# A change to a kernel

A Trainium2 kernel in raw Bass. Each change is traced through the code before it is run; then its result is given, and at the end why.

## The inputs

From the reference program:

~~~python
D_MODEL = 2048
BATCH = 1
SEQ = 256
DEPTH = 1
PLE_DIM = 256
CHUNK = 128
SGU_GROUPS = 8
SGU_GROUP_DIM = 128
SGU_WIDTH = SGU_GROUPS * SGU_GROUP_DIM
SB_HEADS = 8
SB_HEAD_DIM = 128
SB_WIDTH = SB_HEADS * SB_HEAD_DIM
Q_BLOCK = 128
FFN_HIDDEN = ((8 * D_MODEL + 3 * 256 - 1) // (3 * 256)) * 256
EPS = 1e-6
IN_COLS = 2 * SGU_WIDTH + 3 * SB_WIDTH + 2 * D_MODEL
N_MEM = 256
D_MIX = D_MODEL
D_CONV = 3 * D_MIX // 8
D_POOL = 3 * D_MIX // 8
D_XATT = D_MIX // 4
CONV_HEAD_DIM = 128
CONV_HEADS = D_CONV // CONV_HEAD_DIM
CONV_WIDTH = 3
POOL_WINDOWS = (2, 4, 8, 16)
POOL_GROUPS = len(POOL_WINDOWS)
POOL_GROUP_DIM = D_POOL // POOL_GROUPS
XATT_HEADS = 4
XATT_HEAD_DIM = D_XATT // XATT_HEADS
D_FF = ((8 * D_MODEL // 3 + 255) // 256) * 256
FFN_CONV_WIDTH = 3
D_IN = 3 * D_CONV + D_POOL + D_XATT
_drawn_inputs = setup_inputs
def setup_inputs(seed=0):
    out = dict(first_inputs(seed))
    for name, value in second_inputs(seed + 1).items():
        if name != "x":
            out[name + "_2"] = value
    return out
def setup_inputs(seed=0):
    import zlib
    import numpy as np
    out = dict(_drawn_inputs(seed))
    spreads = {}
    factors = {'sgu_norm_g': 4.246,
     'q_norm_g': 6.023,
     'k_norm_g': 6.213,
     'ple_norm_g': 6.022,
     'g_mem_2': 8.0,
     'pool_scale_2': 8.798,
     'ffn_conv_b_2': 26.861,
     'g_ffn_2': 5.13}
    for name, (base, spread) in spreads.items():
        noise = np.random.default_rng([zlib.crc32(name.encode()), seed]).standard_normal(out[name].shape)
        drawn = base * np.exp(spread * noise) if base else spread * noise
        out[name] = __import__('jax').numpy.asarray(drawn.astype(out[name].dtype))
    for name, factor in factors.items():
        out[name] = (out[name] * factor).astype(out[name].dtype)
    return out
~~~

## The kernel

This version passes the check below. Parts that the changes do not touch are left out, as marked.

~~~python
from contextlib import ExitStack
import numpy as np
import concourse.bass as bass
from concourse import mybir
P = 128
T = 256
D = 2048
FF = 5632
KF = FF // P
# ... lines 10 to 16 stand in the diff
ACT = mybir.ActivationFunctionType
F32 = mybir.dt.float32
# ... lines 19 to 25 stand in the diff
COL = {}
for _name, _n in GAINS:
    COL[_name] = sum(n for _, n in GAINS[:len(COL)])
NCONST = sum(n for _, n in GAINS)
POOL_TILES = ((0, 0), (0, 1), (1, 0), (1, 1), (1, 2), (2, 1), (2, 2))
MIX_ORDER = (12, 14, 0, 6, 8, 10, 2, 4)
class Queue:
    def __init__(self, sem):
        self.sem = sem
# ... lines 35 to 37 left out
    def wait(self, tokens):
        for token in tokens:
            if token is None:
                continue
            if isinstance(token, list):
                self.wait(token)
                continue
            sem, value = token
            if self.waited.get(sem.name, 0) < value:
                self.waited[sem.name] = value
                self.ops.append(lambda e, s=sem, v=value: e.wait_ge(s, v))
    def do(self, fn, *tokens):
        self.wait(tokens)
        self.n += 1
        self.ops.append(lambda e: fn(e).then_inc(self.sem, 1))
        return (self.sem, self.n)
    def plain(self, fn, *tokens):
        self.wait(tokens)
        self.ops.append(fn)
# ... lines 57 to 59 left out
class Loads:
    def __init__(self, queue):
        self.queue = queue
        self.count = {}
    def load(self, sem, dst, src, *tokens):
        self.count[sem.name] = self.count.get(sem.name, 0) + 16
        self.queue.plain(lambda e: e.dma_start(dst, src).then_inc(sem, 16), *tokens)
        return (sem, self.count[sem.name])
class Parts:
    def __init__(self, hi, lo, n):
        self.hi = hi
        self.lo = lo
        self.ready = [None] * n
# ... lines 73 to 75 left out
        self.after = after
# ... lines 77 to 79 left out
def two_block_kernel(nc, t, out):
    with ExitStack() as ctx:
        def sem(name):
            return ctx.enter_context(nc.semaphore(name))
# ... lines 84 to 88 left out
        def view(name, shape, offset, dt=F32):
            return nc.alloc_sbuf_tensor_at(name, shape, dt, offset=offset)
        ps = ctx.enter_context(nc.psum_tensor("ps", [P, 8, 512], F32))
# ... lines 92 to 96 left out
        o_b = reserve(90112)
# ... lines 98 to 105 left out
        assert NCONST * 4 <= 2560 and place[0] <= nc.sbuf_usable_end
        raw = view("raw", [P, RAW, G], o_raw)
        wh = view("wh", [P, RING, G], o_wh, FR)
        wl = view("wl", [P, RING, G], o_wl, FR)
        X = view("X", [P, 2, D], o_x)
        cst = view("cst", [P, NCONST + 1], o_c)
        mats_r = view("mats", [P, 3, P], o_m, FR)
        mats = mats_r[:].bitcast(F32)
        stat = view("stat", [P, 64], o_r)
        part = view("part", [P, T], o_r + 2048)
        small = view("small", [P, 64], o_s)
        tmp = view("tmp", [P, 2048], o_t)
        ident = view("ident", [P, P], o_i)
        Y = view("Y", [P, 1024], o_y)
        Z = view("Z", [P, 1024], o_z)
        YQ = Y.rearrange("p (q g c j) -> p q g c j", q=4, g=2, c=4)
        ZT = Z.rearrange("p (a g c j) -> p c g a j", a=4, g=2, c=4)
        ZA = Z.rearrange("p (a e) -> p a e", a=4)
        TA = tmp[:, 0:1024]
        ST = TA.rearrange("p (b c) -> p b c", b=2)
        TB = tmp[:, 1024:2048]
        strict = mats[:, 2, :]
        SUMS = stat[:, 0:8].rearrange("p (b n) -> p b n", b=2)
        HS = stat[:, 8:16]
        HV = stat[:, 16:24]
        HW = stat[:, 24:32]
        HR = stat[:, 32:40]
        RT = small[:, 0:2]
        RTM = small[:, 2:4]
# ... lines 135 to 140 stand in the diff
        SW = small[:, 48:64]
        mx = small[:, 24:26]
        nb = small[:, 26:28]
        sums = small[:, 28:30]
        rinv = small[:, 30:32]
        def parts(name, off_hi, off_lo, n):
            return Parts(view(name + "_hi", [P, n, T], off_hi, FR), view(name + "_lo", [P, n, T], off_lo, FR), n)
        h1 = parts("h1", o_a, o_a + 16384, 16)
        x1g = parts("x1g", o_a, o_a + 16384, 16)
        x2g = parts("x2g", o_a, o_a + 16384, 16)
        x4g = parts("x4g", o_a, o_a + 16384, 16)
        K = 1024
        U = view("U", [P, 8, T], o_b)
        VS = view("VS", [P, 2, 1024], o_b + 8 * K)
# ... lines 155 to 161 stand in the diff
        mats_in = view("mats_in", [P, 3, P], o_b + 73 * K)
        tri = view("tri", [P, P], o_b + 72 * K)
        SG = view("SG", [P, 8, 2, 512], o_b)
        merged = parts("merged", o_b, o_b + 16 * K, 16)
        ya = parts("ya", o_b + 32 * K, o_b + 40 * K, 8)
        yb = parts("yb", o_b + 48 * K, o_b + 56 * K, 8)
        QN = view("QN", [P, 8, T], o_b + 64 * K)
        KN = view("KN", [P, 8, T], o_b + 72 * K)
        VA = view("VA", [P, 2, 1024], o_b + 80 * K)
        act1 = parts("act1", o_b, o_b + 44 * K, KF)
        act2 = parts("act2", o_b, o_b + 44 * K, KF)
        x3g = parts("x3g", o_b, o_b + 16 * K, 16)
        MR = view("MR", [P, 16, T], o_b + 32 * K)
        mix = parts("mix", o_b + 32 * K, o_b + 48 * K, 16)
        mg = parts("mg", o_b + 48 * K, o_b + 64 * K, 16)
        PR = view("PR", [P, 2, T], o_b + 80 * K)
        pp = parts("pp", o_b + 82 * K, o_b + 84 * K, 2)
        Z1 = view("Z1", [P, 10, T], o_b + 64 * K)
        KX = view("KX", [P, 4, T], o_a + 28 * K)
        VX = view("VX", [P, 2, 512], o_b + 80 * K)
        Z2 = view("Z2", [P, 12, T], o_a)
# ... lines 183 to 193 stand in the diff
        sp = Queue(sem("s_sp"))
        pe = Queue(sem("s_pe"))
        act = Queue(sem("s_act"))
# ... lines 197 to 203 stand in the diff
        granules = []
        todo = {}
        def at(step, fn):
            todo.setdefault(step, []).append(fn)
        def gemm_chunk(src, kind, operand, order, after=None, index=0, bank=None, between=()):
            chunk = Chunk(kind, after)
# ... lines 210 to 216 left out
            for i, k0 in enumerate(order):
                for fn in (f for j, f in between if j == i):
                    fn()
                granules.append((chunk, src[index, i], operand, k0, i == 0, i == len(order) - 1))
# ... lines 221 to 226 left out
        def banks(chunk):
            b = chunk.bank
            return ps[:, b, :], ps[:, b + 1, :]
        def fold(sq, first, *tokens):
            k = dve.do(lambda e: e.tensor_tensor(sq[:, 0:512], sq[:, 0:512], sq[:, 512:1024], ALU.add), *tokens)
            if first:
                return dve.do(lambda e: e.tensor_tensor(part[:], sq[:, 0:T], sq[:, T:2 * T], ALU.add), k,
                              part_tok.get("pe"), part_tok.get("inv"))
            k = dve.do(lambda e: e.tensor_tensor(sq[:, 0:T], sq[:, 0:T], sq[:, T:2 * T], ALU.add), k)
            return dve.do(lambda e: e.tensor_tensor(part[:], part[:], sq[:, 0:T], ALU.add), k)
        def norm_sum(p_tok, norm):
            for b in range(2):
                norm["sum"] = pe.do(lambda e, b=b: e.matmul(ps[:, 6, b:b + 1], part[:, b * P:(b + 1) * P],
                                                            one, start=True, stop=True), p_tok, bank_free[6])
            part_tok["pe"] = norm["sum"]
        def norm_end(step, norm):
            rt = norm["rt"]
            def root():
                v = dve.do(lambda e: e.tensor_scalar(vt, ps[:, 6, 0:2], 1.0 / D, EPS, ALU.mult, ALU.add), norm["sum"])
                bank_free[6] = v
                norm["v"] = act.do(lambda e: e.activation(rt, vt, ACT.Sqrt), v)
            def invert():
                norm["tok"] = inverse(rt, vt, wt, norm["v"])
                part_tok["inv"] = norm["tok"]
            at(step, root)
            at(step + 1, invert)
        def squares(n, tok, norm):
            for b in range(2):
                norm["sq"] = act.do(lambda e, b=b: e.activation(TB[:, 512 * b:512 * b + 512],
                                                                X[:, b, 512 * n:512 * n + 512], ACT.Square,
                                                                accum_out=SUMS[:, b, n:n + 1]),
                                    tok, part_tok.get("tb"))
            part_tok["tb"] = norm["sq"]
        def rows_root(norm):
            k = dve.do(lambda e: e.tensor_reduce(vt, SUMS, AX_X, ALU.add), norm["sq"])
            v = dve.do(lambda e: e.tensor_scalar(vt, vt, 1.0 / D, EPS, ALU.mult, ALU.add), k)
# ... lines 263 to 271 left out
        def spread(step, j, src, src_tok, gname, dest, free, norm, gap=4):
            got = {}
            def first():
                got["hi"] = []
                for c in range(4 * j, 4 * j + 4):
                    got["hi"].append(act.do(lambda e, c=c: e.activation(dest.hi[:, c, :], src[:, c, :], ACT.Copy,
                                                                        scale=gain(gname, c)), src_tok(), free()))
# ... lines 279 to 293 left out
        part_tok = {}
# ... lines 295 to 299 left out
        turned = {"n": 0, "y": [], "z": []}
        def turn(src, *tokens):
            n = turned["n"]
            turned["n"] += 1
            for b in range(2):
                done = dve.do(lambda e, b=b: e.transpose(YQ[:, :, b].rearrange("p q c j -> p c q j"),
                                                         src[:, b, :].rearrange("p (c q j) -> p c q j", c=4, q=4)),
                              *tokens, turned["y"])
            there = moves.load(s_rows[n % 2], rows_out[n % 2], Y[:], done)
            for q in range(4):
                back = moves.load(s_turn[n % 4], ZA[32 * q:32 * q + 32],
                                  rows_out[n % 2, :, 256 * q:256 * q + 256].rearrange("(a i) e -> i a e", a=4),
                                  there, turned["z"])
            turned["y"] = there
            turned["rows"] = done
            return back
        def split_turned(dest, c, tok):
            for h in range(2):
                hi_, lo_ = (tiles(x[:, c:c + 4, :])[:, :, h] for x in (dest.hi, dest.lo))
                hi = act.do(lambda e, o=hi_, h=h: e.copy(o, ZT[:, :, h]), tok)
                lo = dve.do(lambda e, o=lo_, i=hi_, h=h: e.tensor_tensor(o, ZT[:, :, h], i.bitcast(F32), ALU.subtract), hi)
            turned["z"] = lo
            for k in range(c, c + 4):
                dest.ready[k] = lo
        def turn_now(src, tok, bk):
            for c in range(4):
                for b in range(2):
                    at_ = (c % 2) * T + b * P
                    done = pe.do(lambda e, c=c, b=b, at_=at_: e.transpose(
                        ps[:, bk + c // 2, at_:at_ + P], src[:, b, c * P:(c + 1) * P], ident[:]),
                        tok, bank_free[bk], bank_free[bk + 1], got_mats["ident"])
            return done
        def turned_tile(bk, c):
            return ps[:, bk + c // 2, (c % 2) * T:(c % 2 + 1) * T]
        def tiles(x):
            return x.rearrange("p c (g a j) -> p c g a j", g=2, a=4)
        def unfold(s, n, tok, gname, dest, free, norm):
            g = {}
            xs = X[:, :, 512 * n:512 * n + 512]
            soon = n == 3 and norm is not norm4
            def a():
                squares(n, tok, norm)
                if not soon:
                    g["t"] = turn(xs, tok)
            def b():
                if soon:
                    g["t"] = turn_now(xs, tok, 6)
                for i in range(4):
                    c = 4 * n + i
                    src = turned_tile(6, i) if soon else ZT[:, i:i + 1]
                    as_src = (lambda v, c=c: v[:, c, :]) if soon else (lambda v, c=c: tiles(v[:, c:c + 1, :]))
                    hi = act.do(lambda e, c=c, s=src, f=as_src: e.activation(f(dest.hi), s, ACT.Copy, scale=gain(gname, c)),
                                g["t"], free())
                    if soon and i % 2 == 0:
                        first = (c, src, as_src)
                        continue
                    for c, src, as_src in ((first, (c, src, as_src)) if soon else ((c, src, as_src),)):
                        for h in range(1 if soon else 2):
                            half = (lambda v: v) if soon else (lambda v, h=h: v[:, 0, h])
                            dest.ready[c] = dve.do(lambda e, c=c, s=src, f=as_src, h=half: e.scalar_tensor_tensor(
                                h(f(dest.lo)), h(s), gain(gname, c), h(f(dest.hi).bitcast(F32)), ALU.mult, ALU.subtract),
                                hi)
                if soon:
                    bank_free[6] = bank_free[7] = [hi, dest.ready[c]]
                else:
                    turned["z"] = [hi, dest.ready[c]]
# ... lines 366 to 370 left out
        def residual(gname, dest, norm, free, n):
            def after(s, chunk):
                tok = [dve.do(lambda e, b=b: e.tensor_tensor(
                    X[:, b, 512 * n:512 * n + 512], banks(chunk)[b], X[:, b, 512 * n:512 * n + 512], ALU.add),
                    chunk.done, got_mats["x"]) for b in range(2)]
                chunk.drained = list(tok)
                unfold(s, n, tok, gname, dest, free, norm)
            return after
        st_tok = {}
        norm1 = {"rt": RT}
        norm2 = {"rt": RT}
        norm3 = {"rt": RT}
        norm4 = {"rt": RT}
        normm = {"rt": RTM}
# ... lines 385 to 392 stand in the diff
        pe.wait([t_zero, t_one])
        for i in range(WARM):
            pe.plain(lambda e: e.matmul(ps[:, 0, 0:P], warm[:], warm[:], start=True, stop=True))
# ... lines 396 to 407 stand in the diff
            sq = TB if j % 2 == 0 else TA
            g = {}
            def a():
                g["sq"] = act.do(lambda e: e.activation(sq, XT[:, 4 * j:4 * j + 4, :].rearrange("p k t -> p (k t)"),
                                                        ACT.Square), t_x[2 * j + 1], sq_tok.get(j - 2))
            def b():
                sq_tok[j] = part_tok["tb"] = fold(sq, j == 0, g["sq"], sq_tok.get(j - 1))
# ... lines 415 to 419 left out
        def constants():
            act.wait([got_mats["cst"]])
            dve.wait([got_mats["cst"]])
            got_mats["mats"] = act.do(lambda e: e.copy(mats_r[:], mats_in[:]), got_mats["raw"])
            got_mats["gq"] = dve.do(lambda e: e.tensor_scalar(gqs, gain("gq", 0), float(P) ** -0.5, None, ALU.mult))
# ... lines 425 to 428 left out
        def after_vsgu(n):
            def after(s, chunk):
# ... lines 431 to 434 left out
                def z():
                    for b in range(2):
                        tok.append(act.do(lambda e, b=b: e.activation(VS[:, b, sl], banks(chunk)[b],
                                                                      ACT.Gelu_apprx_tanh, scale=RT[:, b:b + 1]),
# ... lines 439 to 443 left out
                def a():
                    g["sq"] = act.do(lambda e: e.activation(TA.rearrange("p (b c) -> p b c", b=2), VS[:, :, sl],
                                                            ACT.Square), tok)
                def b():
                    k = dve.do(lambda e: e.tensor_reduce(ss, TA.rearrange("p (g c) -> p g c", c=P), AX_X, ALU.add),
                               g["sq"])
                    g["s"] = dve.do(lambda e: e.tensor_scalar(sv, ss, 1.0 / P, EPS, ALU.mult, ALU.add), k)
# ... lines 451 to 465 left out
        def after_u(n):
            def after(s, chunk):
                rows = rows1[n]
                g = {}
                def a():
                    g["u"] = [act.do(lambda e, b=b: e.activation(rows[:, b, :], banks(chunk)[b], ACT.Gelu_apprx_tanh,
                                                                 scale=RT[:, b:b + 1]), chunk.done, norm1["tok"])
# ... lines 473 to 494 left out
        bank_free = {4: None, 5: None, 6: None, 7: None}
        def sgu_pair(step, q):
            bk = 6 + q % 2
# ... lines 498 to 505 left out
            def b():
                g["y"] = []
                for i in range(2):
                    gg = 2 * q + i
                    m = TA[:, i * T:(i + 1) * T].rearrange("p (b t) -> p b t", b=2)
                    tok = dve.do(lambda e, i=i, gg=gg, m=m: e.scalar_tensor_tensor(
# ... lines 512 to 519 left out
            def d():
                tok = dve.do(lambda e: e.tensor_tensor(ya.lo[:, 2 * q:2 * q + 2, :], U[:, 2 * q:2 * q + 2, :],
# ... lines 522 to 527 left out
        def after_qk(dst, g_ap, n):
            def after(s, chunk):
                rows = rows1[n]
# ... lines 531 to 536 left out
                    k = dve.do(lambda e: e.tensor_reduce(HS, TB.rearrange("p (g c) -> p g c", c=P), AX_X, ALU.add), g["sq"])
# ... lines 538 to 568 left out
        def after_va(n):
            def after(s, chunk):
                sl = slice(512 * n, 512 * n + 512)
                tok = [act.do(lambda e, b=b: e.activation(VA[:, b, sl], banks(chunk)[b], ACT.Copy,
                                                          scale=RT[:, b:b + 1]), chunk.done) for b in range(2)]
# ... lines 574 to 600 left out
        def head(step, h):
            base = 384 + 768 * (h % 2)
# ... lines 603 to 628 left out
                g["lo"] = dve.do(lambda e: e.tensor_tensor(TL[:], LM, TH[:].bitcast(F32), ALU.subtract), g["hi"])
            def f3():
                pe.wait([g["lo"], bank_free[5]])
# ... lines 632 to 667 left out
        def after_ub(n):
            def after(s, chunk):
                tok = [dve.do(lambda e, b=b: e.tensor_tensor(ST[:, b, :], banks(chunk)[b], SG[:, 4 + n, b, :], ALU.mult),
# ... lines 671 to 702 left out
        def after_ffn1(n):
            def after(s, chunk):
                g = {}
                h0 = T * (n % 2)
                def z():
                    g["s"] = [act.do(lambda e, b=b: e.activation(ST[:, b, h0:h0 + T], banks(chunk)[b][:, 0:T], ACT.Silu,
                                                                 scale=RT[:, b:b + 1]),
# ... lines 710 to 751 left out
        def after_ple(n):
            def after(s, chunk):
                def a():
                    tok = [dve.do(lambda e, b=b: e.tensor_tensor(ST[:, b, :], banks(chunk)[b], ST[:, b, :], ALU.mult),
# ... lines 756 to 759 left out
                    xt = st_tok["free"] = dve.do(lambda e: e.tensor_tensor(xs, xs, ST, ALU.add), tok)
# ... lines 761 to 768 left out
        def after_z(name, uses, scale, norm):
            def after(s, chunk):
# ... lines 771 to 776 left out
                def c():
                    z_tok[name] = []
                    turned["z"] = []
                    for i, (what, j) in enumerate(uses):
                        if what == "u":
                            tok = conv_tok[j] = dve.do(lambda e, i=i, j=j: e.tensor_tensor(
                                tiles(CU[:, j:j + 1, :]), ZT[:, 2 * i:2 * i + 1], ZT[:, 2 * i + 1:2 * i + 2], ALU.mult),
                                g["t"])
                        elif what == "cb":
                            for h in range(2):
                                tok = dve.do(lambda e, i=i, j=j, h=h: e.tensor_tensor(
# ... lines 788 to 814 left out
        def after_vx(s, chunk):
            kv_tok["v"] = [act.do(lambda e, b=b: e.activation(VX[:, b, :], banks(chunk)[b], ACT.Copy,
                                                              scale=RTM[:, b:b + 1]), chunk.done, normm["tok"])
# ... lines 818 to 883 left out
        def pool_tile(step, i):
# ... lines 885 to 887 left out
            def a():
                k0 = dve.do(lambda e: e.tensor_tensor(W1[:, 1:], v[:, 1:], v[:, 0:T - 1], ALU.add),
# ... lines 890 to 893 left out
            def widen(which):
                for f in which:
                    src, dst, sh = g["at"]
# ... lines 897 to 901 left out
            def a3():
                src = g["at"][0]
                inv16 = cst[:, COL["inv16"] + 16 * i:COL["inv16"] + 16 * i + 16]
                k2 = dve.do(lambda e: e.tensor_tensor(scr, src[:, 0:16], inv16, ALU.mult), g["k"])
                k3 = dve.do(lambda e: e.scalar_tensor_tensor(v[:, 16:], src[:, 16:], gain("inv", i), v[:, 16:],
                                                             ALU.mult, ALU.subtract), g["k"])
                g["v"] = [k3, dve.do(lambda e: e.tensor_tensor(v[:, 0:16], scr, v[:, 0:16], ALU.subtract), k2)]
                pt_tok[i] = g["v"]
            def b():
                g["hi"] = act.do(lambda e: e.copy(pool.hi[:, i, :], v), g["v"], kv_last.done)
            def c():
                pool.ready[i] = dve.do(lambda e: e.tensor_tensor(pool.lo[:, i, :], v, pool.hi[:, i, :].bitcast(F32),
                                                                 ALU.subtract), g["hi"])
# ... lines 915 to 921 left out
        def conv_taps(step, j):
            g = {}
            def a():
                g["o"] = act.do(lambda e: e.activation(CW[:, j, :], CU[:, j, :], ACT.Copy, scale=gain("conv", 12 + j)),
                                conv_tok[j])
            def b():
                o = dve.do(lambda e: e.scalar_tensor_tensor(CW[:, j, 1:], CU[:, j, 0:T - 1], gain("conv", 6 + j),
                                                            CW[:, j, 1:], ALU.mult, ALU.add), g["o"])
                conv_tok[j] = dve.do(lambda e: e.scalar_tensor_tensor(CW[:, j, 2:], CU[:, j, 0:T - 2], gain("conv", j),
                                                                      CW[:, j, 2:], ALU.mult, ALU.add), o)
            at(step, a)
            at(step + 1, b)
        def conv_split(step, j):
            g = {}
            def a():
                g["hi"] = act.do(lambda e: e.copy(mix.hi[:, j:j + 2, :], CU[:, j:j + 2, :]), conv_tok[j])
            def b():
                mix.ready[j] = mix.ready[j + 1] = dve.do(lambda e: e.tensor_tensor(
                    mix.lo[:, j:j + 2, :], CU[:, j:j + 2, :], mix.hi[:, j:j + 2, :].bitcast(F32), ALU.subtract), g["hi"])
# ... lines 941 to 943 left out
        for n in range(4):
            ch = gemm_chunk(t["w_in2"], "N", x3g, pairs16, after_z(3 + n, z_uses[n], RT, norm4), 3 + n)
            for i, (what, j) in enumerate(z_uses[n]):
# ... lines 947 to 951 left out
        def after_pool(q):
            def after(s, chunk):
                bk = banks(chunk)
                for c in range(3):
                    src = bk[c // 2][:, (c % 2) * T:(c % 2 + 1) * T]
                    m = 6 + 3 * q + c
                    hi = dve.do(lambda e, src=src, m=m, c=c: e.tensor_scalar(mix.hi[:, m, :], src,
                                                                             gain("pscale", 3 * q + c), None,
                                                                             ALU.mult), chunk.done)
                    mix.ready[m] = dve.do(lambda e, src=src, m=m, c=c: e.scalar_tensor_tensor(
                        mix.lo[:, m, :], src, gain("pscale", 3 * q + c), mix.hi[:, m, :].bitcast(F32),
                        ALU.mult, ALU.subtract), hi)
                chunk.drained = [mix.ready[6 + 3 * q + 2]]
                bank_free[chunk.bank] = bank_free[chunk.bank + 1] = chunk.drained
            return after
        def pool_product(q):
            gemm_chunk(t["pool_w"], "P", pool, (3 * q,), after_pool(q), q, 4)
        pool_product(0)
        for n in range(4):
            gemm_chunk(t["w_out"], "N", mix, MIX_ORDER, residual("ffn2", x4g, norm5, lambda: None, n), n,
# ... lines 972 to 991 stand in the diff
                    for c in range(4):
                        o = dve.do(lambda e, c=c: e.scalar_tensor_tensor(
# ... lines 994 to 1004 stand in the diff
                    g["m"] = dve.do(lambda e: e.tensor_tensor(TB[:, 0:512], TB[:, 0:512], TB[:, 512:1024], ALU.mult),
                                    g["s"])
                def f():
                    g["hi"] = act.do(lambda e: e.copy(hi, TB[:, 0:512]), g["m"])
                def h():
                    tk = dve.do(lambda e: e.tensor_tensor(lo, TB[:, 0:512], hi.bitcast(F32), ALU.subtract), g["hi"])
# ... lines 1011 to 1019 stand in the diff
        fin = {}
        def load_gf():
            fin["gf"] = loads.load(s_gf, GF[:], t["gfin"].partition_broadcast(P), last_up.done)
# ... lines 1023 to 1028 stand in the diff
                tok = [dve.do(lambda e, b=b: e.tensor_tensor(X[:, b, sl], banks(chunk)[b], X[:, b, sl], ALU.add),
                              chunk.done) for b in range(2)]
                chunk.drained = list(tok)
                def a():
                    squares(n, tok, norm6)
                def b():
                    fin[n] = dve.do(lambda e: e.tensor_tensor(
                        X[:, :, sl], X[:, :, sl], GF[:, sl].unsqueeze(1).broadcast_to([P, 2, 512]), ALU.mult),
# ... lines 1037 to 1072 stand in the diff
            if i < HALVED:
                in_tok[i] = [loads.load((s_half, s_slot)[a][slot], raw[:, slot, 512 * a:512 * a + 512],
                                        granules[i][1][:, 512 * a:512 * a + 512]) for a in range(2)]
                return
            in_tok[i] = loads.load(s_slot[slot], raw[:, slot, :], granules[i][1], lo_tok[i - RAW] if i >= RAW else None)
        def multiply(i, order=((0, 0), (0, 1), (1, 0), (1, 1))):
            chunk, _, operand, k0, first, last = granules[i]
            r = i % RING
            bk = banks(chunk)
            need = [lo_tok[i]]
            if first and chunk.before is not None:
                assert chunk.before.drained
                need.append(chunk.before.drained)
            if chunk.bank >= 4:
                need += [x for x in (bank_free[chunk.bank], bank_free[chunk.bank + 1]) if x is not None]
            if chunk.kind == "P":
                tiles = [(k0 + a, c, wi) for wi, (a, c) in enumerate(POOL_TILES)]
# ... lines 1090 to 1096 stand in the diff
            assert all(x is not None for x in need)
            pe.wait(need)
            mms = []
            if chunk.kind == "N":
                for a, b in order:
                    k = k0 + a
                    w_hi = wh[:, r, 512 * a:512 * a + 512]
                    w_lo = wl[:, r, 512 * a:512 * a + 512]
                    x_hi = operand.hi[:, k, b * P:(b + 1) * P]
                    x_lo = operand.lo[:, k, b * P:(b + 1) * P]
                    start = first and a == 0
# ... lines 1108 to 1113 stand in the diff
                    dst = bk[c // 2][:, (c % 2) * T:(c % 2 + 1) * T]
                    w_hi = wh[:, r, P * wi:P * wi + P]
                    w_lo = wl[:, r, P * wi:P * wi + P]
                    start = first and c // 2 not in opened
                    opened.add(c // 2)
                    stop = last and all(c2 != c for _, c2, _ in tiles[n + 1:])
# ... lines 1120 to 1127 stand in the diff
            dst, lhs, rhs, start, stop = mms[-1]
            pe_tok[i] = pe.do(lambda e: e.matmul(dst, lhs, rhs, start=start, stop=stop, skip_group_check=True))
            chunk.done = pe_tok[i]
# ... lines 1131 to 1137 stand in the diff
                load_x(i)
            fetch(i)
        for i in range(RAW, 6):
            load_x(i)
        beside = {6: lambda: load_x(6), 7: lambda: load_x(7), 8: load_constants, 16: load_sgu}
        for q in range(4):
            beside[100 + 10 * q] = lambda q=q: load_rows(q)
        steps = max(max(todo) + 1, total + RING)
        s = 0
        while s < steps or todo:
# ... lines 1148 to 1156 stand in the diff
                free = pe_tok[s - RING] if s >= RING else None
                r, slot = s % RING, s % RAW
                hi = act.do(lambda e, r=r, slot=slot: e.copy(wh[:, r, :], raw[:, slot, :]), in_tok[s], free)
                lo_tok[s] = dve.do(lambda e, r=r, slot=slot: e.tensor_tensor(
                    wl[:, r, :], raw[:, slot, :], wh[:, r, :].bitcast(F32), ALU.subtract), hi)
            if s < total:
# ... lines 1163 to 1166 left out
            while s in todo:
                for fn in todo.pop(s):
                    fn()
# ... lines 1170 to 1181 left out
        def _(e):
            sp.run(e)
# ... lines 1184 to 1195 left out
def tiles_of(x):
    return np.ascontiguousarray(x.T.reshape(-1, P, x.shape[0]).transpose(1, 0, 2))
def stream(w, order=None):
# ... lines 1199 to 1202 left out
    return np.ascontiguousarray(v).reshape(n // 512, k // 256, P, 1024)
def paired(w):
    k, n = w.shape
    return np.ascontiguousarray(w.reshape(k, 2, n // 512, 256).transpose(0, 2, 1, 3)).reshape(k, n)
def columns(v):
    return v.reshape(-1, P).T
def kernel(**inputs):
# ... lines 1210 to 1212 left out
    i = {k: np.asarray(v) for k, v in inputs.items()}
    w_in = i["w_in"][0]
    cols = lambda a, b: w_in[:, a:b]
    w_in = np.concatenate([cols(1024, 2048), cols(0, 1024), cols(3072, 4096), cols(2048, 3072), cols(4096, 5120),
                           cols(5120, 9216)], axis=1)
    w2 = i["w_in_2"][0]
    tile = lambda base, j: w2[:, base + P * j:base + P * (j + 1)]
    cb, cc, cx = (lambda j: tile(0, j)), (lambda j: tile(768, j)), (lambda j: tile(1536, j))
    w2 = np.concatenate([w2[:, 3072:3584], w2[:, 2304:3072]] + [f(j) for j in range(6) for f in (cc, cx)] +
                        [cb(j) for j in range(6)], axis=1)
    pw = i["pool_w_2"][0]
    pool = np.zeros((2, 1, P, 1024), np.float32)
    for q in range(2):
        for wi, (a, c) in enumerate(POOL_TILES):
            for g in range(2):
                r0, r1 = max(P * a, 192 * g), min(P * a + P, 192 * g + 192)
                c0, c1 = max(P * c, 192 * g), min(P * c + P, 192 * g + 192)
                if r0 < r1 and c0 < c1:
                    pool[q, 0, r0 - P * a:r1 - P * a, P * wi + c0 - P * c:P * wi + c1 - P * c] = \
                        pw[2 * q + g, r0 - 192 * g:r1 - 192 * g, c0 - 192 * g:c1 - 192 * g]
# ... lines 1233 to 1239 stand in the diff
        (1.0 / window).astype(np.float32).T, (window >= 4).astype(np.float32).T, (window >= 8).astype(np.float32).T,
        (window >= 16).astype(np.float32).T,
        (1.0 / count).astype(np.float32).transpose(1, 0, 2).reshape(P, 96)], axis=1)
# ... lines 1243 to 1248 stand in the diff
        "tri": (r <= c).astype(np.float32), "ident": (r == c).astype(np.float32),
        "ws": np.ascontiguousarray(i["w_s"][0].transpose(2, 0, 1)), "bs": np.ascontiguousarray(i["b_s"][0]),
        "w_in": stream(w_in), "w_up_a": stream(i["w_up_a"][0]), "w_up_b": stream(i["w_up_b"][0]),
        "w_o": stream(i["w_o"][0]), "w_ffn_in": stream(paired(i["w_ffn_in"][0])), "w_ffn_out": stream(i["w_ffn_out"][0]),
        "w_ple_gate": stream(i["w_ple_gate"][0]), "w_ple": stream(i["w_ple"][0]), "w_in2": stream(w2),
        "w_kv": stream(i["w_kv_2"][0]), "pool_w": pool,
# ... lines 1255 to 1260 left out
    out = nc.dram_tensor("out_0", (P, 2, D), _mybir.dt.float32, kind="ExternalOutput").ap()
# ... lines 1262 to 1264 left out
    return np.ascontiguousarray(y.transpose(1, 0, 2)).reshape(1, T, D)
~~~

## The check

Each version is built for the chip and then run in the instruction-level simulator with its race detector on. The run must end, and the outputs must be finite and agree with the reference within bounds. A version can fail by a data race, a semaphore race, a deadlock, NaN or inf, wrong values, a read of memory that it has not written, or a refusal by the build. The simulator fills memory that was never written with NaN and refuses most reads of bytes that still belong to an earlier tile.

## Change 1, to the kernel above

~~~diff
--- before.py
+++ after.py
@@ -10,7 +10,7 @@
 EPS = 1e-6
 RAW = 4
 RING = 4
-WARM = 12
+WARM = 8
 HALVED = 3
 G = 1024
 ALU = mybir.AluOpType
@@ -19,7 +19,7 @@
 FR = mybir.dt.float32r
 AX_X = mybir.AxisListType.X
 GAINS = (
-    ("attn", 16), ("gq", 1), ("gk", 1), ("sgu", 8), ("ffn", 16), ("ple", 16), ("mix", 16), ("mem", 16),
+    ("gq", 1), ("gk", 1), ("sgu", 8), ("ffn", 16), ("ple", 16), ("mix", 16), ("mem", 16),
     ("ffn2", 16), ("conv", 18), ("pscale", 6), ("fconv", 264), ("fbias", 88),
     ("inv", 6), ("m4", 6), ("m8", 6), ("m16", 6), ("inv16", 96),
 )
@@ -135,6 +135,7 @@
         SS = small[:, 4:20]
         gqs = cst[:, NCONST:NCONST + 1]
         one = stat[:, 40:41]
+        BASE = stat[:, 42:44]
         vt = small[:, 20:22]
         wt = small[:, 22:24]
         SV = small[:, 32:48]
@@ -155,7 +156,9 @@
         WS = view("WS", [P, 8, P], o_b + 16 * K)
         BS = view("BS", [P, 8, P], o_b + 20 * K)
         rows1 = [view(f"rows1{i}", [P, 2, 512], o_b + (24 + 4 * i) * K) for i in range(2)]
-        XT = view("XT", [P, 16, T], o_b + 32 * K)
+        XG = view("XG", [P, 16 + 16 * T], o_b + 32 * K)
+        X0 = XG[:, 0:16 + T]
+        XT = XG[:, 16:].rearrange("p (k t) -> p k t", k=16)
         TH = view("TH", [P, 384], o_r + 1024, FR)
         TL = view("TL", [P, 384], o_t, FR)
         warm = view("warm", [P, P], o_b + 60 * K)
@@ -183,11 +186,12 @@
         pool = parts("pool", o_a + 16384, o_a + 16384 + 6 * K, 6)
         rows2 = view("rows2", [P, 2, 512], o_b + 84 * K)
         GF = view("GF", [P, D], o_a)
+        FW = view("FW", [P, 4, T], o_b + 40 * K)
         s_slot = [sem(f"s_slot{i}") for i in range(RAW)]
         s_half = [sem(f"s_half{i}") for i in range(HALVED)]
         s_in = [sem(f"s_in{i}") for i in range(8)]
-        s_attn, s_cst, s_mats, s_misc, s_late, s_mem, s_out, s_ident, s_x, s_gf = (sem(n) for n in (
-            "s_attn", "s_cst", "s_mats", "s_misc", "s_late", "s_mem", "s_out", "s_ident", "s_x", "s_gf"))
+        s_attn, s_cst, s_mats, s_misc, s_late, s_mem, s_out, s_out2, s_ident, s_x, s_gf = (sem(n) for n in (
+            "s_attn", "s_cst", "s_mats", "s_misc", "s_late", "s_mem", "s_out", "s_out2", "s_ident", "s_x", "s_gf"))
         s_turn = [sem(f"s_turn{i}") for i in range(4)]
         s_rows = [sem(f"s_rows{i}") for i in range(2)]
         rows_out = nc.dram_tensor("rows", (2, P, 1024), F32, kind="Internal").ap()
@@ -197,7 +201,7 @@
         dve = Queue(sem("s_dve"))
         gp = Queue(sem("s_gp"))
         loads = Loads(sp)
-        early = Loads(act)
+        beside_act = Loads(act)
         moves = Loads(gp)
         def gain(name, i):
             return cst[:, COL[name] + i:COL[name] + i + 1]
@@ -385,8 +389,8 @@
         norm5 = {"rt": RT}
         norm6 = {"rt": RT}
         LSET = "natural_log_exp_and_others"
-        t_attn = early.load(s_attn, cst[:, 0:16], t["cst"][:, 0:16])
-        t_x = [early.load(s_in[0], XT[:, 0:2, :], t["xt"][:, 0:2, :])]
+        t_first = beside_act.load(s_attn, X0, t["x0"])
+        t_x = [beside_act.load(s_in[0], XT[:, 1, :], t["xt"][:, 1, :])]
         act.plain(lambda e: e.preload_act_table_set("gelu_apprx_tanh_and_others"))
         t_zero = dve.do(lambda e: e.memset(warm[:], 0.0))
         t_one = dve.do(lambda e: e.memset(one, 1.0))
@@ -396,12 +400,14 @@
         def load_x(j):
             t_x.append(loads.load(s_in[j], XT[:, 2 * j:2 * j + 2, :], t["xt"][:, 2 * j:2 * j + 2, :]))
         got_mats = {}
-        act.wait([t_attn])
-        dve.wait([t_attn])
+        act.wait([t_first])
+        dve.wait([t_first])
         def first_x(c):
-            hi = act.do(lambda e: e.activation(h1.hi[:, c, :], XT[:, c, :], ACT.Copy, scale=gain("attn", c)), t_x[c // 2])
+            src, scale = X0[:, 16:] if c == 0 else XT[:, c, :], X0[:, c:c + 1]
+            hi = act.do(lambda e: e.activation(h1.hi[:, c, :], src, ACT.Copy, scale=scale), t_x[c // 2] if c else None)
             h1.ready[c] = dve.do(lambda e: e.scalar_tensor_tensor(
-                h1.lo[:, c, :], XT[:, c, :], gain("attn", c), h1.hi[:, c, :].bitcast(F32), ALU.mult, ALU.subtract), hi)
+                h1.lo[:, c, :], src, scale, h1.hi[:, c, :].bitcast(F32), ALU.mult, ALU.subtract), hi)
+            return hi
         for c in range(2 * HALVED, 16):
             at(c // 2, lambda c=c: first_x(c))
         def first_sum(j):
@@ -972,20 +978,23 @@
                        between=((2, lambda: pool_product(1)),) if n == 0 else ())
         def after_ffn2(n):
             def after(s, chunk):
-                bk = 4 + 2 * (n % 2)
-                F = ps[:, bk:bk + 2, :].rearrange("p b (k t) -> p (b k) t", k=2)
+                F = FW if n < 21 else TA.rearrange("p (k t) -> p k t", k=4)
                 C = TB.rearrange("p (k t) -> p k t", k=4)
                 g = {}
                 def z():
                     g["st"] = stage_rows(chunk, ST, RT, norm5["tok"], st_tok.get("free"))
                 def y():
-                    g["t"] = st_tok["free"] = turn_now(ST, g["st"], bk)
+                    g["t"] = turn(ST, g["st"])
+                    st_tok["free"] = turned["rows"]
+                def w():
+                    turned["z"] = g["f"] = [act.do(lambda e, h=h: e.copy(tiles(F)[:, :, h], ZT[:, :, h]), g["t"],
+                                                   part_tok.get("f"), st_tok["free"]) for h in range(2)]
                 hi = act2.hi[:, 2 * n:2 * n + 2, :].rearrange("p k t -> p (k t)")
                 lo = act2.lo[:, 2 * n:2 * n + 2, :].rearrange("p k t -> p (k t)")
                 def a():
                     g["c"] = [act.do(lambda e, c=c: e.activation(C[:, c, :], F[:, c, :], ACT.Identity,
                                                                  scale=gain("fconv", 176 + 4 * n + c),
-                                                                 bias=gain("fbias", 4 * n + c)), g["t"], part_tok["tb"])
+                                                                 bias=gain("fbias", 4 * n + c)), g["f"], part_tok["tb"])
                               for c in range(4)]
                 def b():
                     g["o"] = []
@@ -994,11 +1003,12 @@
                             C[:, c, 1:], F[:, c, 0:T - 1], gain("fconv", 88 + 4 * n + c), C[:, c, 1:],
                             ALU.mult, ALU.add), g["c"][c])
                         g["o"].append(o)
+                def b2():
                     for c in range(4):
                         g["o"][c] = dve.do(lambda e, c=c: e.scalar_tensor_tensor(
                             C[:, c, 2:], F[:, c, 0:T - 2], gain("fconv", 4 * n + c), C[:, c, 2:],
                             ALU.mult, ALU.add), g["o"][c])
-                    bank_free[bk] = bank_free[bk + 1] = [g["c"], g["o"]]
+                    part_tok["f"] = [g["c"], g["o"]]
                 def c_():
                     g["s"] = act.do(lambda e: e.activation(TB[:, 0:512], TB[:, 0:512], ACT.Silu), g["o"])
                 def d():
@@ -1011,9 +1021,9 @@
                     act2.ready[2 * n] = act2.ready[2 * n + 1] = tk
                     part_tok["tb"] = tk
                 z()
-                at(s + 2, y)
-                for i, fn in enumerate((a, b, c_, d, f, h)):
-                    at(s + 2 + i, fn)
+                at(s + 1, y)
+                for i, fn in enumerate((w, a, b, b2, c_, d, f, h)):
+                    at(s + 9 + i - (i > 5), fn)
             return after
         for n in range(22):
             last_up = gemm_chunk(t["w_up2"], "N", x4g, pairs16, after_ffn2(n), n)
@@ -1023,6 +1033,8 @@
         at(len(granules) + RING, load_gf)
         def store(b, c0, c1, tok):
             fin["out"] = loads.load(s_out, out[:, b, c0:c1], X[:, b, c0:c1], tok)
+        def store_beside(b, c0, c1, tok):
+            fin["out2"] = beside_act.load(s_out2, out[:, b, c0:c1], X[:, b, c0:c1], tok)
         def after_down(n):
             def after(s, chunk):
                 sl = slice(512 * n, 512 * n + 512)
@@ -1037,36 +1049,41 @@
                         norm6["sq"], fin["gf"])
                 at(s + 1, a)
                 at(s + 2, b)
+                def base():
+                    k = dve.do(lambda e: e.tensor_reduce(BASE, SUMS[:, :, 0:3], AX_X, ALU.add), norm6["sq"])
+                    fin["base"] = dve.do(lambda e: e.tensor_scalar(BASE, BASE, 1.0 / D, EPS, ALU.mult, ALU.add), k)
                 if n == 2:
+                    at(s + 3, base)
                     at(s + 3, lambda: act.plain(lambda e: e.preload_act_table_set("sqrt_and_others")))
             def last(s, chunk):
                 sl = slice(1536, 2048)
                 for b in range(2):
                     finish_rows(b, sl, dve.do(lambda e, b=b: e.tensor_tensor(
                         X[:, b, sl], banks(chunk)[b], X[:, b, sl], ALU.add), (chunk.half, chunk.done)[b]))
-                sp.wait([fin["out"]])
+                sp.wait([fin["out"], fin["out2"]])
             return after if n < 3 else last
         def finish_rows(b, sl, tok):
             v, w, r = vt[:, b:b + 1], wt[:, b:b + 1], RT[:, b:b + 1]
             sq = act.do(lambda e: e.activation(TB[:, 512 * b:512 * b + 512], X[:, b, sl], ACT.Square,
                                                accum_out=SUMS[:, b, 3:4]), tok)
-            k = dve.do(lambda e: e.tensor_reduce(v, SUMS[:, b, :], AX_X, ALU.add), sq)
-            k = dve.do(lambda e: e.tensor_scalar(v, v, 1.0 / D, EPS, ALU.mult, ALU.add), k)
+            k = dve.do(lambda e: e.scalar_tensor_tensor(v, SUMS[:, b, 3:4], 1.0 / D, BASE[:, b:b + 1], ALU.mult, ALU.add),
+                       sq, fin["base"])
             done = inverse(r, v, w, act.do(lambda e: e.activation(r, v, ACT.Sqrt), k))
-            def by_act(c0, c1):
-                store(b, c0, c1, act.do(lambda e: e.activation(X[:, b, c0:c1], X[:, b, c0:c1], ACT.Copy, scale=r),
+            def by_act(where, c0, c1):
+                where(b, c0, c1, act.do(lambda e: e.activation(X[:, b, c0:c1], X[:, b, c0:c1], ACT.Copy, scale=r),
                                         done, fin[2]))
             store(b, 1024, 1536, dve.do(lambda e: e.tensor_scalar(X[:, b, 1024:1536], X[:, b, 1024:1536], r, None,
                                                                   ALU.mult), done, fin[2]))
-            by_act(0, 512)
+            by_act(store, 0, 512)
             store(b, 1536, 2048, dve.do(lambda e: e.scalar_tensor_tensor(X[:, b, sl], X[:, b, sl], r, GF[:, sl],
                                                                          ALU.mult, ALU.mult), done))
-            by_act(512, 1024)
+            by_act(store_beside, 512, 1024)
         for n in range(4):
             gemm_chunk(t["w_down"], "N", act2, pairs44, after_down(n), n)
         total = len(granules)
         lo_tok = [None] * total
         pe_tok = [None] * total
+        first_tok = {}
         in_tok = [None] * total
         def fetch(i):
             slot = i % RAW
@@ -1090,7 +1107,11 @@
             else:
                 tiles = [(k0 + a, c, 4 * a + c) for a in range(2) for c in range(4)]
             if i < HALVED:
-                halves = [(lo_tok[i][a], operand.ready[k0 + a]) for a in range(2)]
+                stages = {}
+                for a in range(2):
+                    stages[6 * a] = first_tok[i, a]
+                    stages[6 * a + 2] = [operand.ready[k0 + a]]
+                    stages[6 * a + 4] = [lo_tok[i][a]]
                 need = []
             else:
                 need += [operand.ready[k] for k in sorted({k for k, _, _ in tiles})]
@@ -1108,6 +1129,8 @@
                     stop = last and a == 1
                     mms += [(bk[b], x_hi, w_hi, start, False), (bk[b], x_hi, w_lo, False, False),
                             (bk[b], x_lo, w_hi, False, stop)]
+                if i < HALVED:
+                    mms = [mms[6 * a + 3 * b + part] for a in range(2) for part in (0, 2, 1) for b in range(2)]
             else:
                 opened = set()
                 for n, (k, c, wi) in enumerate(tiles):
@@ -1120,8 +1143,8 @@
                     mms += [(dst, w_hi, operand.hi[:, k, :], start, False), (dst, w_hi, operand.lo[:, k, :], False, False),
                             (dst, w_lo, operand.hi[:, k, :], False, stop)]
             for n, (dst, lhs, rhs, start, stop) in enumerate(mms[:-1]):
-                if i < HALVED and n % 6 == 0:
-                    pe.wait(halves[n // 6])
+                if i < HALVED:
+                    pe.wait(stages.get(n, []))
                 def one(e, a=(dst, lhs, rhs), s=start, p=stop):
                     return e.matmul(*a, start=s, stop=p, skip_group_check=True)
                 pe.plain(one)
@@ -1131,7 +1154,7 @@
         def load_rows(q):
             got_mats["x"] = loads.load(s_x, X[:, :, 512 * q:512 * q + 512], t["x"][:, :, 512 * q:512 * q + 512])
         def load_constants():
-            got_mats["cst"] = loads.load(s_cst, cst[:, 16:NCONST], t["cst"][:, 16:NCONST])
+            got_mats["cst"] = loads.load(s_cst, cst[:, 0:NCONST], t["cst"])
             got_mats["raw"] = loads.load(s_mats, mats_in[:], t["mats"])
         for i in range(RAW):
             if i > 0:
@@ -1148,9 +1171,10 @@
             if s < HALVED:
                 lo_tok[s] = []
                 for a in range(2):
-                    first_x(2 * s + a)
+                    x_hi = first_x(2 * s + a)
                     c = slice(512 * a, 512 * a + 512)
                     hi = act.do(lambda e, s=s, c=c: e.copy(wh[:, s, c], raw[:, s, c]), in_tok[s][a])
+                    first_tok[s, a] = [x_hi, hi]
                     lo_tok[s].append(dve.do(lambda e, s=s, c=c: e.tensor_tensor(
                         wl[:, s, c], raw[:, s, c], wh[:, s, c].bitcast(F32), ALU.subtract), hi))
             elif s < total:
@@ -1233,7 +1257,7 @@
     window = np.repeat(np.array([2, 4, 8, 16]), 192).reshape(6, P)
     count = np.minimum(np.arange(16)[None, None, :] + 1.0, window[:, :, None])
     cst = np.concatenate([
-        columns(i["attn_norm_g"]), columns(i["q_norm_g"]), columns(i["k_norm_g"]), columns(i["sgu_norm_g"]),
+        columns(i["q_norm_g"]), columns(i["k_norm_g"]), columns(i["sgu_norm_g"]),
         columns(i["ffn_norm_g"]), columns(i["ple_norm_g"]), columns(i["g_mix_2"]), columns(i["g_mem_2"]),
         columns(i["g_ffn_2"]), columns(i["conv_w_2"]), columns(i["pool_scale_2"]),
         columns(paired(i["ffn_conv_w_2"][0])), columns(paired(i["ffn_conv_b_2"])),
@@ -1243,6 +1267,7 @@
     r, c = np.arange(P)[:, None], np.arange(P)[None, :]
     arrays = {
         "x": np.ascontiguousarray(i["x"][0].reshape(2, P, D).transpose(1, 0, 2)), "gfin": i["g_final_2"],
+        "x0": np.concatenate([columns(i["attn_norm_g"]), tiles_of(i["x"][0])[:, 0]], axis=1),
         "xt": tiles_of(i["x"][0]), "p": tiles_of(i["p"][0, 0]), "mem": tiles_of(i["mem_2"][0]),
         "cst": np.ascontiguousarray(cst),
         "mats": np.ascontiguousarray(np.stack([np.ones((P, P)), r > c, r < c], axis=1).astype(np.float32)),
~~~

### Trace

1. The hunks, in order.
- `WARM` 12 to 8: fewer warm-up matmuls on bank 0.
- `GAINS` loses "attn": `COL` shifts by 16, the host `cst` follows.
- `BASE = stat[:, 42:44]`, new.
- `XG` at o_b+32K holds `X0` (16 gains plus tile 0) and `XT`, moved by 64 bytes.
- `FW` [P,4,T] at o_b+40K, new.
- `s_out2` is new; `early` becomes `beside_act`.
- First loads: `X0` on `s_attn`, `XT[:,1,:]` on `s_in[0]`; `first_x` takes its scale from `X0`.
- `after_ffn2`: `turn_now` into PSUM is replaced by `turn` (`Y`, `rows_out`, `Z`), new `w` and `b2`, token `part_tok["f"]`, new step offsets.
- `store_beside`, `base`, `finish_rows`: final norm and stores.
- `first_tok`, `stages`, reordered `mms` for the first three granules.
- `load_constants` loads all of `cst`; host gains "x0".

2. `XG` and `X0`. The size is (16+4096)·4 = 16448 bytes, ending at o_b+48K+64. Does the tail hit a live view? `warm` is at 60K; `yb.hi` (48K) and `ya` (32K) are written after the first projections, whose operand `h1` is made from `XT`. `X0` is [P,272], the host array 16+256 columns. Tile 0 of `XT` aliases `X0[:,16:]`; both `act.wait([t_first])` and `dve.wait([t_first])` cover it. Tile 1 waits `t_x[0]`, tiles 2j and 2j+1 wait `t_x[j]`. `first_sum(0)` squares tiles 0..3 on ACT after `t_first`, `t_x[0]` (waited in `first_x(1)`) and `t_x[1]`. Each semaphore carries one DMA. All covered.

3. Constants. No printed line still uses `gain("attn", ...)`; `gqs` at column NCONST lies outside the loaded `0:NCONST`. `constants()` waits `got_mats["cst"]` on ACT and DVE.

4. Reordered matmuls. Index 6a+3b+part gives for a=0: 0,3,2,5,1,4, that is hi·hi on both banks (with `start`), then x_lo·w_hi, then x_hi·w_lo. `stages[0]` = `[x_hi, hi]`, `stages[2]` = `operand.ready` (h1.lo), `stages[4]` = `lo_tok[i][a]` (wl). Keys 6, 8, 10 repeat this for a=1, all below n=11, and the last matmul follows the wait at 10. `stop` is false because granules 0..2 are not last of 8. Each bank still opens with its `start` matmul.

5. Steps of `after_ffn2`. K=2048 gives 8 granules per chunk, so s(n+1) = s+8. Offsets `9 + i - (i > 5)`: w 9, a 10, b 11, b2 12, c_ 13, d 14, f 14, h 15; y at 1. So y(n+1) falls on s+9, the step of w(n). `at(s+9, w)` of chunk n is appended at step s, y(n+1) at step s+8, so w(n) is traced first and `turned["z"]` holds w(n) when `turn` of n+1 issues its `ZA` loads. The WAR on `Z` is closed by `there, turned["z"]`.

6. Chains inside `turn`. The transposes into `Y` wait `turned["y"]`, the previous `there`. `rows_out[n%2]` is rewritten two turns later: does anything order it after the old `back` reads? The GpSimd queue waited on `turned["z"]` = w(n) during turn n+1, and w(n) waited on `back(n)` at its full count of 64 per use, so turn n+2 is behind it. For the first ffn2 turn, `turned["z"]` is the last setting from an earlier consumer; `unfold` n=3 of x4g takes the `soon` path and leaves the n=2 tokens, which cover those reads. `ST` (TA): z(n+1) waits `st_tok["free"] = turned["rows"]`, the last transpose of y(n).

7. `F`, `C` and TB. w(n) waits `part_tok["f"]`, set in b2(n-1) at s+4, traced earlier. a(n) waits `g["f"]` and `part_tok["tb"]`, set in h(n-1) at s+7. The DVE reads of `F` in b wait `g["c"][c]`, an ACT tick after w. h(n) at s+15 precedes a(n+1) at s+18. Closed on every trip.

8. Where `FW` lies. `act2.hi` spans 0..44K with tile k at kK, so `FW` is tiles 40..43, written by f(20) (40, 41) and f(21) (42, 43). f(20) waits d(20), after c_(20), after b2(20), the last read of `FW`; chunk 21 uses TA. Sound. Earlier content: 32K..64K is `mix`, hi tiles 8..11 at 40..44K, read by PE in the `w_out` gemm. w(0) follows z(0), which takes `chunk`, a `w_up2` chunk done after all `w_out` matmuls; the Trainium skill, "PSUM — Partial Sum Buffer", states that matmuls complete in program order. The body of `stage_rows` is left out. `FW` is float32 over float32r bytes that the ACT later rewrites as float32r, before PE reads them.

9. Chunk 21 in TA. w(21) overwrites `ST` after `st_tok["free"]`, the transposes of y(21), and z(21) is before these. The first three `w_down` callbacks use TB in `squares`, waiting `part_tok.get("tb")`.

10. Readiness of `act2` for `w_down`. With L the last `w_up2` granule, h(21) was at s+7 and is now at s+15; h(20) at s+7, h(19) at s-1. `w_down` granule j needs tiles of `pairs44[j]`; in ascending order tile 42 is needed about 21 steps after L, tile 40 about 20. `assert all(x is not None ...)` holds. The first `after_down` comes 22 steps on, so its `squares` is traced after h(21). The definition of `pairs44` is left out.

11. `GF` at o_a waits `last_up.done`, unchanged; nothing new reads o_a.

12. `BASE`. `stat` columns in use: 0..39, `one` at 40; 42:44 are free. `base` at s+3 of n=2 waits `norm6["sq"]`, the last Square of n=2; `SUMS[:,:,0:3]` comes from n=0..2, each chained through `part_tok["tb"]`. The reduce [P,2,3] to [P,2] is legal on DVE. `finish_rows` computes S3/D + (S012/D + EPS), the same value, waiting `sq` and `fin["base"]`. Operands are all [P,1] SBUF at partition 0, the scalar an immediate. Does b=1's Square clash with b=0's read? Columns 3 and 7 of `stat` differ.

13. Stores. `store_beside` issues from ACT through `plain` with the activation token, so `wait_ge` on `s_act` precedes the `dma_start`; DMAs from ACT are legal per the Trainium skill, "DMA: Bandwidth & Descriptors". `s_out2` counts 16 and 32, `s_out` six stores to 96. `last` ends with `sp.wait([fin["out"], fin["out2"]])` on the full totals only, 96 and 32, so no partial count is waited on. Output ranges 0:512, 512:1024, 1024:1536, 1536:2048 remain covered for each b.

14. Removed waits. `bank_free[4..7]` is no longer set in ffn2, and nothing there touches those banks now. No cycle appears: every token waited on is traced before its waiter.

15. Weighing. No certain fault was found. The riskiest new accesses are the copies in `w` into `FW` and TA and the reuse of `Z` on the shared step s+9; they are closed by `part_tok.get("f"), st_tok["free"]` and by `turned["z"] = g["f"]` being set before the next `turn`. A residual risk lies in a race through omitted lines such as `stage_rows`. The forecast is a pass.

Verdict before the run: it passes the check (chance of passing: 80 in 100).

### Result

The version passed the check. It also gave the right result on a Trainium2 chip.

## Why change 1 passed

A near version read memory that it had not written, or went out of bounds:

~~~text
RuntimeError: Attempt to read data for sbuf tensor XT_76 (id: 33) accessed memory that's potentially conflicting with
  - X0_77 (line 90, 
~~~

From that version to this one:

~~~diff
--- before.py
+++ after.py
@@ -157,6 +157,7 @@
         BS = view("BS", [P, 8, P], o_b + 20 * K)
         rows1 = [view(f"rows1{i}", [P, 2, 512], o_b + (24 + 4 * i) * K) for i in range(2)]
-        XT = view("XT", [P, 16, T], o_b + 32 * K)
-        X0 = view("X0", [P, 16 + T], o_b + 32 * K - 64)
+        XG = view("XG", [P, 16 + 16 * T], o_b + 32 * K)
+        X0 = XG[:, 0:16 + T]
+        XT = XG[:, 16:].rearrange("p (k t) -> p k t", k=16)
         TH = view("TH", [P, 384], o_r + 1024, FR)
         TL = view("TL", [P, 384], o_t, FR)
@@ -389,5 +390,5 @@
         norm6 = {"rt": RT}
         LSET = "natural_log_exp_and_others"
-        t_first = beside_act.load(s_attn, X0[:], t["x0"])
+        t_first = beside_act.load(s_attn, X0, t["x0"])
         t_x = [beside_act.load(s_in[0], XT[:, 1, :], t["xt"][:, 1, :])]
         act.plain(lambda e: e.preload_act_table_set("gelu_apprx_tanh_and_others"))
~~~

The weakest place is tile 0 of `XT`. The change no longer loads it under that name: `X0` brings the 16 gains and tile 0 in one DMA, and `XT[:, 1, :]` is loaded alone. Yet `first_sum` still squares `XT[:, 4 * j:4 * j + 4, :]`, which for j=0 includes tile 0.

The deciding rule is the simulator's, shown by the message: it refuses most reads through one tensor of bytes that belong to another. In the near version `X0` was its own `view` at `o_b + 32 * K - 64`, 272·4 = 1088 bytes, so its last 1024 bytes were tile 0 of the separate tensor `XT`. Hence the read of `XT_76` conflicting with `X0_77`. The message does not name the reader; it is likely that Square, since `first_x(0)` reads `X0[:, 16:]`.

`XG = view("XG", [P, 16 + 16 * T], ...)` makes `X0` and `XT` slices of one tensor, so writer and reader share a name. The order comes from `act.wait([t_first])`. Before the change, `XT[:, 0:2, :]` was loaded under `XT` itself.

With the same wait, the near version likely reads the right bytes on a chip; not run. This version ran correctly there.

The trace in hindsight. Step 2 decided it: it saw that tile 0 of `XT` aliases `X0[:,16:]` and closed the order with `t_first`. It did not state that both being slices of `XG` is what makes the read acceptable, and step 15 ranked `FW`, TA and `Z` as riskier.

Resting on left-out lines: step 2 (the step at which `first_sum` is traced), step 4 (the `order` passed to `multiply`), step 8 (`stage_rows`), step 10 (`pairs44`), step 14 (the banks of the `w_up2` chunks). The result settles the `stage_rows` and `pairs44` doubts: the build accepted the kernel and the race detector reported nothing.

To carry over. When a load is merged so that part of a buffer arrives under a new SBUF view, list every remaining read of those bytes. Check that each goes through the tensor that wrote them, for instance as slices of one allocation, as well as waiting on the new load's semaphore.
